# A change to a kernel

A Trainium2 kernel in Tile for eight cores. Each change is traced through the code before it is run; then its result is given, and at the end why.

## The inputs

From the reference program:

~~~python
D_MODEL = 2048
BATCH = 1
SEQ = 256
DEPTH = 1
N_META = 16
HEAD_DIM = 64
MIX_WIDTH = D_MODEL
RWKV_WIDTH = MIX_WIDTH // 2
SB_WIDTH = MIX_WIDTH - RWKV_WIDTH
RWKV_HEADS = RWKV_WIDTH // HEAD_DIM
SB_HEADS = SB_WIDTH // HEAD_DIM
DECAY_LORA = 64
ICLR_LORA = 64
GATE_LORA = 160
RWKV_COLS = 3 * RWKV_WIDTH + DECAY_LORA + ICLR_LORA + GATE_LORA
SB_COLS = 3 * SB_WIDTH
IN_COLS = RWKV_COLS + SB_COLS
D_FF = ((8 * D_MODEL // 3 + 255) // 256) * 256
CONV_WIDTH = 3
SB_BLOCK = 128
DEEPNORM_ALPHA = (2.0 * DEPTH) ** 0.25
DEEPNORM_BETA = (8.0 * DEPTH) ** -0.25
LN_EPS = 1e-5
GN_EPS = 64e-5
RMS_EPS = 1e-6
kernel_name = "hymba_rwkv7_stickbreak_deepnorm_convffn"
_first_inputs = setup_float32
_narrow_inputs = setup_float32
~~~

## The kernel

This version passes the check below. Parts that the changes do not touch are left out, as marked.

~~~python
import math
import ml_dtypes
import numpy as np
import concourse.bass as bass
import concourse.tile as tile
from concourse import mybir
AF = mybir.ActivationFunctionType
OP = mybir.AluOpType
BF = mybir.dt.bfloat16
F32 = mybir.dt.float32
GR = [list(range(8))]
T = 272
# ... lines 13 to 15 left out
LAM = math.exp(-0.5)
CH = [(0, 96), (96, 192), (192, 272)]
# ... lines 18 to 28 left out
class _Consts:
    def __init__(self):
        self.cols, self.off, self.n = [], {}, 0
    def add(self, name, a):
        b = np.zeros((128, a.shape[1]), np.float32)
        b[: a.shape[0]] = a
        self.off[name] = (self.n, a.shape[1])
        self.cols.append(b)
        self.n += a.shape[1]
    def table(self):
        return np.concatenate(self.cols, axis=1)
def _consts():
    i = np.arange(128)
    c = _Consts()
    blk = (i[:, None] // 64 == i[None, :] // 64).astype(np.float32)
    c.add("blk", blk)
    c.add("cen", np.eye(128) - blk / 64)
    c.add("blk64", blk / 64)
    c.add("ntri", -(i[:, None] >= i[None, :]).astype(np.float32))
    c.add("nones", -np.ones((128, 128)))
# ... lines 49 to 58 stand in the diff
    for p in range(128):
        for t in range(2):
            sel[p, t * 32 + 2 * (p % 16) + t] = 1
    c.add("sel", sel)
    f = _Consts()
    f.add("avg8", (i[:, None] // 8 == i[None, :] // 8) / 8.0)
    f.add("avg4", (i[:, None] % 32 == i[None, :] % 32) / 4.0)
    f.add("ones", np.ones((128, 128)))
    return c, f
def kernel(tc, ins, outs):
    _kernel(tc, ins, outs)
def _kernel(tc, ins, outs, dbg=None):
    nc = tc.nc
    V, S, G, P = nc.vector, nc.scalar, nc.gpsimd, nc.tensor
    out = outs[0]
    cb, cf = _consts()
    tab = nc.inline_tensor(cb.table().astype(ml_dtypes.bfloat16), name="ctab")
    tabf = nc.inline_tensor(cf.table().astype(np.float32), name="ftab")
    with tc.sbuf_pool(name="sb", bufs=1) as pool, tc.psum_pool(name="ps", bufs=1) as pp, tc.manual_schedule():
        def sb(name, shape, dt=BF, tag=None, bufs=None):
# ... lines 79 to 86 stand in the diff
        pid = nc.sync.partition_id()
        pidv = nc.vector.partition_id()
        pidg = nc.gpsimd.partition_id()
        X01 = sb("X01", [128, 2, 2048], tag="xf", bufs=1)
        x0, x1 = X01[:, 0, :], X01[:, 1, :]
        nc.sync.dma_start(out=x0, in_=ins["x"][0, 0:128, :])
        nc.sync.dma_start(out=x1, in_=ins["x"][0, 128:256, :])
        xm = sb("xm", [128, 256])
        rA, rB, rC, rD = sb("rA", [32, 128]), sb("rB", [32, 128]), sb("rC", [64, 128]), sb("rD", [32, 128])
        nc.scalar.dma_start(out=xm[:], in_=ins["meta_tokens"][:, :].rearrange("t (c f) -> (t c) f", f=256))
        nc.scalar.dma_start(out=rA[0:16, :], in_=ins["emb_ln_g"][:].rearrange("(k p) -> k p", p=128))
        nc.scalar.dma_start(out=rA[16:32, :], in_=ins["emb_ln_b"][:].rearrange("(k p) -> k p", p=128))
        CF = sb("cf", [128, cf.n], F32)
        nc.scalar.dma_start(out=CF[:], in_=tabf[:, :])
        S.preload_act_table_set("natural_log_exp_and_others")
        w_in = ins["w_in"][0]
        wl = sb("wl", [128, 16, 288], tag="wl", bufs=1)
        nc.sync.dma_start(out=wl[:], in_=w_in[:, 3072:3360].rearrange("(k p) n -> p k n", p=128))
        W = {}
        Wall = sb("Wall", [128, 6, 16, 128], tag="big", bufs=1)
        CB = sb("cb", [128, cb.n])
# ... lines 108 to 114 stand in the diff
        G.memset(ident, 1.0)
        G.affine_select(ident, ident, [[1, 128]], OP.is_equal, 0.0, base=0, channel_multiplier=-1)
        V.memset(rB[:], 0.0)
        V.memset(rC[:], 0.0)
        V.memset(rD[:], 0.0)
        eps = sb("eps", [128, 4], F32)
        V.memset(eps[:, 0:1], 1e-5)
        V.memset(eps[:, 1:2], 64e-5)
        V.memset(eps[:, 2:3], 1e-6)
        V.memset(eps[:, 3:4], 8 * math.log(2.0))
        mu = ins["rwkv_mu"]
        w2a2 = sb("w2a2", [128, 128])
        G.dma_start(out=rB[0:3, :], in_=mu[0, 0:3072].rearrange("(k c) -> k c", c=1024)[:, bass.ds(pidg * 128, 128)])
        G.dma_start(out=rB[3:5, :], in_=mu[0, 3072:3328].rearrange("(k p) -> k p", p=128))
        for r, n in ((5, "rwkv_w0"), (6, "rwkv_a0"), (7, "rwkv_k_k"), (8, "rwkv_k_a")):
            G.dma_start(out=rB[r:r + 1, :], in_=ins[n][0:1, :])
        G.dma_start(out=w2a2[0:64, :], in_=ins["rwkv_w2"][0])
        G.dma_start(out=w2a2[64:128, :], in_=ins["rwkv_a2"][0])
        nc.sync.dma_start(out=CB[:], in_=tab[:, :])
        G.memset(Wall[0:1, 0, 0, 0:1], 0.0)
# ... lines 135 to 137 left out
        loadw("sq", 3360)
        loadw("sk", 4384)
        loadw("sv", 5408)
        nc.sync.dma_start(out=rD[0:1, :], in_=ins["rwkv_r_k"][0:1, :, :].rearrange("a h d -> a (h d)"))
        for r, n in ((1, "rwkv_gn_g"), (2, "rwkv_gn_b"), (3, "sb_norm_g")):
            nc.sync.dma_start(out=rD[r:r + 1, :], in_=ins[n][0:1, :])
        nc.sync.dma_start(out=rD[4:5, 0:32], in_=mu[0:1, 3328:3360])
# ... lines 145 to 154 left out
        nc.sync.dma_start(out=rC[0:16, :], in_=ins["ln1_g"][0, :].rearrange("(k p) -> k p", p=128))
        nc.sync.dma_start(out=rC[16:32, :], in_=ins["ln1_b"][0, :].rearrange("(k p) -> k p", p=128))
        for i in range(3):
            nc.sync.dma_start(out=rC[32 + 6 * i: 37 + 6 * i, :], in_=ins["ffn_conv_w"][0, i, 0:640].rearrange("(k p) -> k p", p=128))
            nc.sync.dma_start(out=rC[37 + 6 * i: 38 + 6 * i, 0:64], in_=ins["ffn_conv_w"][0, i:i + 1, 640:704])
        nc.sync.dma_start(out=rC[50:55, :], in_=ins["ffn_conv_b"][0, 0:640].rearrange("(k p) -> k p", p=128))
        nc.sync.dma_start(out=rC[55:56, 0:64], in_=ins["ffn_conv_b"][0:1, 640:704])
        nc.sync.dma_start(out=rC[56:58, :], in_=ins["ln1_g"][0, bass.ds(pid * 256, 256)].rearrange("(k p) -> k p", p=128))
        st = sb("st", [128, 9, 6], F32)
        mv = sb("mv", [128, 3, 2], F32)
        rstd = sb("rstd", [128, 3], F32)
        nmr = sb("nmr", [128, 3], F32)
        def rs_nm(i):
            S.activation(rstd[:, i:i + 1], mv[:, i, 1:2], AF.Ln, bias=eps[:, 0:1])
            S.activation(rstd[:, i:i + 1], rstd[:, i:i + 1], AF.Exp, scale=-0.5)
        def nrm(i, ap):
# ... lines 171 to 180 stand in the diff
            V.bn_stats(st[:, c, :], x0[:, 512 * c:512 * c + 512])
        V.bn_aggr(mv[:, 0, :], st[:, 0:4, :])
        rs_nm(0)
        junk = hT[:].rearrange("p k t -> p (k t)")[:, 0:1024]
        ac = sb("ac", [128, 2], F32)
        S.activation(junk, x1[:, 1024:2048], AF.Identity, scale=1.0 / 2048, accum_out=ac[:, 0:1])
        S.activation(junk, x1[:, 1024:2048], AF.Square, scale=2048.0 ** -0.5, accum_out=ac[:, 1:2])
        for c in range(2):
            V.bn_stats(st[:, 4 + c, :], x1[:, 512 * c:512 * c + 512])
        V.bn_aggr(mv[:, 1, :], st[:, 4:6, :])
        V.bn_stats(st[:, 8, :], xm[:])
        V.bn_aggr(mv[:, 2, :], st[:, 8:9, :])
# ... lines 193 to 201 stand in the diff
        V.scalar_tensor_tensor(e1[:, 0:1], mv[:, 1, 0:1], mv[:, 1, 0:1], mv[:, 1, 1:2], OP.mult, OP.add)
        V.scalar_tensor_tensor(mv[:, 1, 0:1], mv[:, 1, 0:1], 0.5, ac[:, 0:1], OP.mult, OP.add)
        V.scalar_tensor_tensor(e1[:, 1:2], e1[:, 0:1], 0.5, ac[:, 1:2], OP.mult, OP.add)
# ... lines 205 to 215 stand in the diff
        V.tensor_tensor(mm2[:], mv[:, 2, 0:1], mv[:, 2, 0:1], OP.mult)
        V.tensor_tensor(mv[:, 2, 1:2], mp[:, 1:2], mm2[:], OP.subtract)
        rs_nm(2)
        S.preload_act_table_set("sigmoid_and_others")
        nrm(1, x1)
# ... lines 221 to 515 stand in the diff
                else:
# ... lines 517 to 524 stand in the diff
        pc = ps()
        P.matmul(pc[:, 0:T], lhsT=C("cen"), rhs=yb[:], start=True, stop=True)
        ysq = sb("ysq", [128, T])
        S.activation(ysq[:], pc[:, 0:T], AF.Square)
        pv = ps()
        P.matmul(pv[:, 0:T], lhsT=C("blk64"), rhs=ysq[:], start=True, stop=True)
        grs = sb("grs", [128, T], F32, "q2", 1)
        S.activation(grs[:], pv[:, 0:T], AF.Ln, bias=eps[:, 1:2])
        S.activation(grs[:], grs[:], AF.Exp, scale=-0.5)
        gt = sb("gt", [128, T], F32, "q3", 1)
        V.scalar_tensor_tensor(gt[:], pc[:, 0:T], colD[:, 1:2], grs[:], OP.mult, OP.mult)
        V.scalar_tensor_tensor(gt[:], gt[:], colD[:, 2:3], bon[:], OP.add, OP.add)
        V.tensor_tensor(yrw[:], gt[:, T0:T], gg[:, T0:T], OP.mult)
        dump("yrw", yrw[:])
        ES = sb("ES", [128, 2, 8, N1], tag="es", bufs=1)
        esb, erw = ES[:, 0], ES[:, 1]
        def allgather(dst, src, pat="R p f -> S p R f"):
            with tc.collective(replica_groups=GR, shared_outs=[dst], sems=1) as cc:
                (r,) = cc.sems
                inc = cc.remote_dma_broadcast_einops(dst, src, remote_sem=r, repeat=pat)
# ... lines 545 to 551 left out
        wd = sb("wd", [128, 6, 2048], tag="big", bufs=1)
# ... lines 553 to 555 left out
        for n in ("ln1_g", "ln1_b", "ln2_g", "ln2_b"):
            bc[n] = sb("bc_" + n, [128, 512])
            for g in range(4):
                nc.sync.dma_start(out=bc[n][32 * g:32 * g + 32, :], in_=ins[n][0:1, 512 * g:512 * g + 512].broadcast_to([32, 512]))
        U = sb("U", [128, 8, 2, N1 + 2], tag="wl", bufs=1)
        V.tensor_copy(U[:, :, :, N1:N1 + 1], colC[:, 0:16].rearrange("p (r m) -> p r m", m=2).unsqueeze(3))
        V.tensor_copy(U[:, :, :, N1 + 1:N1 + 2], colC[:, 16:32].rearrange("p (r m) -> p r m", m=2).unsqueeze(3))
        ub, uq, ug = sb("ub", [128, 2, N1]), sb("uq", [128, 2, N1]), sb("ug", [128, 2, N1])
        hown = sb("hown", [128, 2, N1])
        V.tensor_copy(hown[:], hT[:, bass.ds(pidv * 2, 2), T0:T])
        for m in range(2):
            a = ps()
            for k in list(range(8, 16)) + list(range(8)):
                src = erw[:, k, :] if k < 8 else esb[:, k - 8, :]
                P.matmul(a[:, 0:N1], lhsT=wo[:, k, 128 * m:128 * m + 128], rhs=src, start=k == 8, stop=k == 7)
            V.scalar_tensor_tensor(ub[:, m, :], hown[:, m, :], ALPHA, a[:, 0:N1], OP.mult, OP.add)
            S.activation(uq[:, m, :], ub[:, m, :], AF.Square)
            V.tensor_scalar(ug[:, m, :], ub[:, m, :], colC[:, 56 + m:57 + m], None, OP.mult)
# ... lines 574 to 576 left out
        for i, t in enumerate((ub, uq)):
# ... lines 578 to 580 left out
            S.copy(strow[:, i * N1:(i + 1) * N1], a[0:1, 0:N1])
# ... lines 582 to 587 left out
        mean, rs1, mr1 = sb("mean", [128, T], F32, "q5", 1)[:, 0:N1], sb("rs1", [128, T], F32, "q6", 1)[:, 0:N1], sb("mr1", [128, T], F32, "q7", 1)[:, 0:N1]
        S.mul(mean[:], p1[:, 0:N1], 1.0 / 2048)
        S.activation(mr1[:], mean[:], AF.Square)
        V.scalar_tensor_tensor(rs1[:], p2[:, 0:N1], 1.0 / 2048, mr1[:], OP.mult, OP.subtract)
        V.tensor_scalar(rs1[:], rs1[:], 0.0, 1e-5, OP.max, OP.add)
        S.activation(rs1[:], rs1[:], AF.Ln)
        S.activation(rs1[:], rs1[:], AF.Exp, scale=-0.5)
# ... lines 595 to 601 left out
        pr = ps()
        for z in range(2):
            P.matmul(pr[:, z:z + 1], lhsT=ro[:, z].rearrange("p g t -> p (g t)"), rhs=Cf("ones")[0:1, 0:1], start=True, stop=True)
        rsc = sb("rsc", [128, 2], F32)
        V.tensor_copy(rsc[:, 0:1], pr[:, 0:1])
        V.tensor_scalar(rsc[:, 1:2], pr[:, 1:2], -ALPHA, None, OP.mult)
        pr = ps()
        for g in range(4):
            for j in range(4):
                P.matmul(pr[32 * g:32 * g + 32, 128 * j:128 * j + 128], lhsT=uo[:, 4 * g + j, :], rhs=ident, start=True, stop=True)
        res = sb("res", [128, 512], F32)
        V.tensor_scalar(res[:], pr[:], rsc[:, 0:1], ALPHA, OP.mult, OP.mult)
# ... lines 614 to 617 left out
        cw = lambda i, t: colC[:, 32 + 6 * i + t: 33 + 6 * i + t]
        V.tensor_tensor(wsum[:], colC[:, 32:38], colC[:, 38:44], OP.add)
        V.tensor_tensor(wsum[:], wsum[:], colC[:, 44:50], OP.add)
        act = sb("act", [128, 6, 256])
        Uk = U[:].rearrange("p r m f -> p (r m) f")
        def up(lo):
            a = ps()
            for k in range(16):
                P.matmul(a[:, 0:N1 + 2], lhsT=wu[:, k, lo:lo + 128], rhs=Uk[:, k, :], start=k == 0, stop=k == 15)
            return a
        for t in (5, 0, 1, 2, 3, 4):
# ... lines 629 to 631 left out
            go, vo = slice(0, n), (slice(64, 128) if t == 5 else slice(0, 128))
            cc_ = sb("cc%d" % t, [128, 4], F32)
            V.tensor_scalar(cc_[0:n, 0:1], pg_[go, N1:N1 + 1], -1.0, None, OP.mult)
            V.scalar_tensor_tensor(cc_[0:n, 1:2], pg_[go, N1 + 1:N1 + 2], wsum[0:n, t:t + 1], colC[0:n, 50 + t:51 + t], OP.mult, OP.add)
            V.tensor_scalar(cc_[0:n, 2:3], pv_[vo, N1:N1 + 1], -1.0, None, OP.mult)
            V.tensor_copy(cc_[0:n, 3:4], pv_[vo, N1 + 1:N1 + 2])
            gt_ = sb("gt%d" % t, [128, N1], F32, "fgt", 2)
            V.tensor_tensor(gt_[0:n], pg_[go, 0:N1], rs1[0:n], OP.mult)
            V.scalar_tensor_tensor(gt_[0:n], mr1[0:n], cc_[0:n, 0:1], gt_[0:n], OP.mult, OP.add)
            sv_ = sb("sv%d" % t, [128, 256], F32, "fsv", 2)
            S.activation(sv_[0:n], gt_[0:n, 0:256], AF.Copy, scale=cw(0, t)[0:n])
            V.scalar_tensor_tensor(sv_[0:n], gt_[0:n, 1:257], cw(1, t)[0:n], sv_[0:n], OP.mult, OP.add)
            V.scalar_tensor_tensor(sv_[0:n], gt_[0:n, 2:258], cw(2, t)[0:n], sv_[0:n], OP.mult, OP.add)
            sl_ = sb("sl%d" % t, [128, 256], F32, "fsl", 2)
            S.activation(sl_[0:n], sv_[0:n], AF.Silu, bias=cc_[0:n, 1:2])
            vt_ = sb("vt%d" % t, [128, 256], F32, "fvt", 2)
# ... lines 648 to 655 left out
        sel = C("sel").rearrange("p (t m) -> p t m", t=2)
        PA = sb("PA", [128, 4, 2, 512], tag="hT", bufs=1)
        RE = sb("RE", [128, 4, 2, 512], tag="es", bufs=1)
        for j in range(4):
            part, recv = PA[:, j], RE[:, j]
            for t in range(2):
                a = ps()
                for i, k in enumerate((5, 0, 1, 2, 3, 4)):
                    n = 64 if k == 5 else 128
                    P.matmul(a[:], lhsT=av[0:n, k, t], rhs=wv[0:n, k, j], start=i == 0, stop=i == 5)
                (V.tensor_copy if t else S.copy)(part[:, t, :], a[:])
            with tc.collective(replica_groups=GR, shared_outs=[recv], sems=1) as cc:
                (r,) = cc.sems
                inc = cc.remote_dma_broadcast_einops(recv, part, remote_sem=r, rearrange="R (S i) t c -> S (R i) t c", sizes={"S": 8, "i": 16})
# ... lines 670 to 683 left out
        V.scalar_tensor_tensor(f4[:, 2:3], f4[:, 0:1], f4[:, 0:1], f4[:, 1:2], OP.mult, OP.subtract)
# ... lines 685 to 696 left out
~~~

## The check

Each version is built for the chip and then run in the instruction-level simulator with its race detector on. The run must end, and the outputs must be finite and agree with the reference within bounds. A version can fail by a data race, a semaphore race, a deadlock, NaN or inf, wrong values, a read of memory that it has not written, or a refusal by the build. The simulator fills memory that was never written with NaN and refuses most reads of bytes that still belong to an earlier tile. Tile gives a tile its slot at its first write; tiles of one tag take their slots in the order in which the code first writes them, while other ready work may be reordered; a deadlock over slots is found when the kernel is built.

## Change 1, to the kernel above

~~~diff
--- before.py
+++ after.py
@@ -49,10 +49,11 @@
     s = np.arange(96)
     su = (s[:, None] < s[None, :]).astype(np.float32)
     iu = (s[:, None] <= s[None, :]).astype(np.float32)
-    c.add("m4", np.concatenate([-su, iu, su, iu], axis=1))
     off = lambda m: ((s[:, None] // (2 * m) == s[None, :] // (2 * m)) & (s[:, None] // m % 2 == 1) & (s[None, :] // m % 2 == 0)).astype(np.float32)
-    c.add("nm1", -off(1))
-    c.add("m1t", off(1).T)
+    c.add("m2", np.concatenate([-su, -off(1)], axis=1))
+    c.add("m3", np.concatenate([iu, su, iu], axis=1))
+    c.add("lv1t", off(1).T + np.eye(96))
+    c.add("id4", np.concatenate([np.eye(96)] * 4, axis=1))
     for m in (2, 4, 8, 16, 32, 64):
         c.add("lv%d" % m, off(m) + np.eye(96))
     sel = np.zeros((128, 64))
@@ -79,8 +80,8 @@
             if tag is None:
                 return pool.tile(shape, dt, name=name)
             return pool.tile(shape, dt, name=name, tag=tag, bufs=bufs)
-        def ps(shape=(128, 512), dt=F32, tag="ps", bufs=4):
-            return pp.tile(list(shape), dt, name=tag, tag=tag, bufs=bufs)
+        def ps(shape=(128, 512), dt=F32, tag="ps"):
+            return pp.tile(list(shape), dt, name=tag, tag=tag, bufs={"ps": 4, "pz": 3, "pj": 1}[tag])
         def dump(name, ap):
             if dbg is not None and name in dbg:
                 nc.sync.dma_start(out=dbg[name][:], in_=ap)
@@ -108,7 +109,7 @@
         def loadw(n, o):
             W[n] = Wall[:, len(W)]
             nc.sync.dma_start(out=W[n], in_=w_in[:, bass.ds(pid * 128 + o, 128)].rearrange("(k p) n -> p k n", p=128))
-        C = lambda n: CB[:, cb.off[n][0]: cb.off[n][0] + cb.off[n][1]]
+        C = lambda n: CB[0:96 if n[0] in "ml" else 128, cb.off[n][0]: cb.off[n][0] + cb.off[n][1]]
         Cf = lambda n: CF[:, cf.off[n][0]: cf.off[n][0] + cf.off[n][1]]
         idt = sb("idt", [128, 128])
         ident = idt[:]
@@ -171,10 +172,16 @@
             V.scalar_tensor_tensor(nmr[:, i:i + 1], mv[:, i, 0:1], -1.0, rstd[:, i:i + 1], OP.mult, OP.mult)
             V.tensor_scalar(ap, ap, rstd[:, i:i + 1], nmr[:, i:i + 1], OP.mult, OP.add)
         hT = sb("hT", [128, 16, T], tag="hT", bufs=1)
+        TP = 288
         cs = sb("cs", [128, 290], F32)
+        sg = sb("sg", [128, TP], F32)
+        km, rm = sb("km", [128, TP], F32), sb("rm", [128, TP], F32)
+        rn, aa = sb("rn", [128, TP], F32, "q1", 1), sb("aa", [128, TP], F32)
+        vm = sb("vm", [128, TP])
+        for t_ in (sg, km, rm, rn, aa, vm):
+            G.memset(t_[:, T:TP], 0.0)
         V.memset(cs[:, 0:1], 0.0)
-        V.memset(cs[:, T + 1:290], 0.0)
-        wm = ps(tag="pz", bufs=2)
+        wm = ps(tag="pj")
         for i in range(12):
             P.matmul(wm[:], lhsT=ident, rhs=x0[:, 512 * (i % 4):512 * (i % 4) + 512], start=True, stop=True)
         for c in range(4):
@@ -193,9 +200,9 @@
         me = sb("me", [128, 2], F32)
         V.tensor_copy(me[:, 0:1], mv[:, 2, 0:1])
         V.scalar_tensor_tensor(me[:, 1:2], mv[:, 2, 0:1], mv[:, 2, 0:1], mv[:, 2, 1:2], OP.mult, OP.add)
-        mp = ps(tag="pz", bufs=2)
+        mp = ps(tag="pj")
         P.matmul(mp[:, 0:2], lhsT=Cf("avg8"), rhs=me[:], start=True, stop=True)
-        rp = ps([128, 1024], BF, "pz", 2)
+        rp = ps([128, 1024], BF, "pz")
         P.transpose(rp[:, 0:32], rA[:], ident[0:32, 0:32])
         nrm(0, x0)
         e1 = sb("e1", [128, 2], F32)
@@ -205,11 +212,12 @@
         V.scalar_tensor_tensor(e1[:, 0:1], mv[:, 1, 0:1], mv[:, 1, 0:1], e1[:, 1:2], OP.mult, OP.subtract)
         V.tensor_scalar(mv[:, 1, 1:2], e1[:, 0:1], -1.0, 0.0, OP.mult, OP.max)
         rs_nm(1)
+        KT = ((0, 3), (3, 6), (6, 9), (9, 13), (13, 16))
         pts = []
-        for k4 in range(4):
-            pt = ps([128, 4, 256], BF, "ps", 4)
-            for kk in range(4):
-                P.transpose(pt[:, kk, 0:128], x0[:, 512 * k4 + 128 * kk:512 * k4 + 128 * kk + 128], ident)
+        for i, (k0, k1) in enumerate(KT):
+            pt = ps([128, 4, 256], BF, "ps" if i < 4 else "pz")
+            for k in range(k0, k1):
+                P.transpose(pt[:, k - k0, 0:128], x0[:, 128 * k:128 * k + 128], ident)
             pts.append(pt)
         mm2 = sb("mm2", [128, 1], F32)
         V.tensor_copy(mv[:, 2, 0:1], mp[:, 0:1])
@@ -221,295 +229,337 @@
         colA = sb("colA", [128, 32], F32)
         V.tensor_copy(colA[:], rp[:, 0:32])
         nrm(2, xm[:])
-        pm = ps([128, 1024], BF, "pz", 2)
+        pm = ps([128, 1024], BF, "pz")
         for h in range(2):
             P.transpose(pm[:, 128 * h:128 * h + 128], xm[:, 128 * h:128 * h + 128], ident)
         hm = sb("hm", [128, 2, 8, 16], F32)
         gv = colA[:, 0:16].rearrange("p (c h) -> p h c", h=2)
         bv = colA[:, 16:32].rearrange("p (c h) -> p h c", h=2)
-        for k4 in range(4):
-            pt = pts[k4]
-            for kk in range(4):
-                k = 4 * k4 + kk
-                P.transpose(pt[:, kk, 128:256], x1[:, 128 * k:128 * k + 128], ident)
-            for kk in range(4):
-                k = 4 * k4 + kk
-                if k % 2 == 0 or k == 15:
-                    V.tensor_scalar(hT[:, k, 16:T], pt[:, kk, :], colA[:, k:k + 1], colA[:, 16 + k:17 + k], OP.mult, OP.add)
+        for h in range(2):
+            V.tensor_tensor(hm[:, h], pm[:, 128 * h:128 * h + 128].rearrange("p (t c) -> p c t", c=8), gv[:, h, :].unsqueeze(2).broadcast_to([128, 8, 16]), OP.mult)
+            G.tensor_tensor(hT[:, h::2, 0:16], hm[:, h], bv[:, h, :].unsqueeze(2).broadcast_to([128, 8, 16]), OP.add)
+        for i, (k0, k1) in enumerate(KT):
+            pt = pts[i]
+            for k in range(k0, k1):
+                P.transpose(pt[:, k - k0, 128:256], x1[:, 128 * k:128 * k + 128], ident)
+        for i, (k0, k1) in enumerate(KT):
+            pt = pts[i]
+            for k in range(k0, k1):
+                if i % 2 == 0:
+                    V.tensor_scalar(hT[:, k, 16:T], pt[:, k - k0, :], colA[:, k:k + 1], colA[:, 16 + k:17 + k], OP.mult, OP.add)
                 else:
-                    S.activation(hT[:, k, 16:T], pt[:, kk, :], AF.Identity, bias=colA[:, 16 + k:17 + k], scale=colA[:, k:k + 1])
-            if k4 == 1:
-                for h in range(2):
-                    V.tensor_tensor(hm[:, h], pm[:, 128 * h:128 * h + 128].rearrange("p (t c) -> p c t", c=8), gv[:, h, :].unsqueeze(2).broadcast_to([128, 8, 16]), OP.mult)
-                    G.tensor_tensor(hT[:, h::2, 0:16], hm[:, h], bv[:, h, :].unsqueeze(2).broadcast_to([128, 8, 16]), OP.add)
+                    S.activation(hT[:, k, 16:T], pt[:, k - k0, :], AF.Identity, bias=colA[:, 16 + k:17 + k], scale=colA[:, k:k + 1])
         dump("hT", hT[:])
-        rp2 = ps([128, 1024], BF, "pz", 2)
+        rp2 = ps([128, 1024], BF, "pj")
         P.transpose(rp2[:, 0:32], rB[:], ident[0:32, 0:32])
         colB = sb("colB", [128, 32], F32)
         V.tensor_copy(colB[:], rp2[:, 0:32])
         omm = sb("omm", [128, 8], F32)
         V.tensor_scalar(omm[:, 0:5], colB[:, 0:5], -1.0, 1.0, OP.mult, OP.add)
         V.tensor_scalar(omm[:, 6:7], colB[:, 8:9], -1.0, 1.0, OP.mult, OP.add)
-        def projg(a, w, lo, n):
-            for k in range(16):
+        colD = sb("colD", [128, 32], F32)
+        colC = sb("colC", [128, 64], F32)
+        def proj(a, w, lo, n, ks=range(16)):
+            for k in ks:
                 P.matmul(a[0:n, 0:T], lhsT=w[:, k, lo:lo + n], rhs=hT[:, k, :], start=k == 0, stop=k == 15)
-                if k % 4 == 3:
-                    yield
-        def proj(w, lo, n):
-            a = ps()
-            for _ in projg(a, w, lo, n):
-                pass
             return a
-        colD = sb("colD", [128, 32], F32)
-        def mix(a, i, n, name):
-            t = sb(name, [128, T], F32, {"l1": "q1", "l2": "q2", "l3": "q3"}.get(name), 1)
+        def mixa(t, a, i, n, eng):
+            if eng == "act":
+                S.activation(t[0:n, 0:T], a[0:n, 0:T], AF.Identity, scale=omm[0:n, i:i + 1])
+            else:
+                V.tensor_scalar(t[0:n, 0:T], a[0:n, 0:T], omm[0:n, i:i + 1], None, OP.mult)
+        def mixb(t, a, i, n, o=None):
+            o = t if o is None else o
             m = colB[0:n, i:i + 1] if i < 5 else colD[0:n, 4:5]
-            S.activation(t[0:n, :], a[0:n, 0:T], AF.Identity, scale=omm[0:n, i:i + 1])
-            V.scalar_tensor_tensor(t[0:n, 1:T], a[0:n, 0:T - 1], m, t[0:n, 1:T], OP.mult, OP.add)
-            return t
+            V.scalar_tensor_tensor(o[0:n, 1:T], a[0:n, 0:T - 1], m, t[0:n, 1:T], OP.mult, OP.add)
         yrw = sb("yrw", [128, N1])
         ysb = sb("ysb", [128, N1])
         gg = sb("gg", [128, T])
-        colC = sb("colC", [128, 64], F32)
-        ST = [(0, 128), (128, 256), (256, 272)]
-        def side():
-            a = ps([128, 1024], BF, "pz", 2)
-            P.transpose(a[:, 0:32], rD[:], ident[0:32, 0:32])
-            V.tensor_copy(colD[:], a[:, 0:32])
-            V.tensor_scalar(omm[:, 5:6], colD[:, 4:5], -1.0, 1.0, OP.mult, OP.add)
-            qT, kT = sb("qT", [128, T]), sb("kT", [128, T])
-            a = ps(tag="pz", bufs=2)
-            yield from projg(a, W["sq"], 0, 128)
-            S.mul(qT[:], a[:, 0:T], 0.125)
-            a = ps(tag="pz", bufs=2)
-            yield from projg(a, W["sk"], 0, 128)
-            S.copy(kT[:], a[:, 0:T])
-            vt = sb("vt", [128, 3, 128])
-            for i, (s0, s1) in enumerate(ST):
-                a = ps(tag="pz", bufs=2)
-                for k in range(16):
-                    P.matmul(a[0:s1 - s0, 0:128], lhsT=hT[:, k, s0:s1], rhs=W["sv"][:, k, :], start=k == 0, stop=k == 15)
-                    if k % 8 == 7:
-                        yield
-                S.copy(vt[0:s1 - s0, i, :], a[0:s1 - s0, 0:128])
-            lg = sb("lg", [128, 2, T])
-            for j, (lo, n) in enumerate(((128, 128), (256, 32))):
-                a = ps(tag="pz", bufs=2)
-                yield from projg(a, wl, lo, n)
-                t = mix(a, 4 + j, n, "l%d" % (2 + j))
-                G.tensor_scalar(t[0:n], t[0:n], -1.0, 40.0, OP.mult, OP.min)
-                yield
-                S.activation(t[0:n], t[0:n], AF.Exp)
-                S.activation(t[0:n], t[0:n], AF.Ln, bias=1.0)
-                S.activation(lg[0:n, j, :], t[0:n], AF.Exp, scale=-1.0)
-                yield
-            a = ps(tag="pz", bufs=2)
+        qT, kT = sb("qT", [128, T]), sb("kT", [128, T])
+        vt = sb("vt", [128, 3, 128])
+        lg = sb("lg", [128, 2, T])
+        VK = (0, 128, 144)
+        def projs():
+            yield
+            for i in range(3):
+                a = ps(tag="pj")
+                for j in range(0, 16, 8):
+                    for k in range(j, j + 8):
+                        P.matmul(a[:, 0:128], lhsT=hT[:, k, VK[i]:VK[i] + 128], rhs=W["sv"][:, k, :], start=k == 0, stop=k == 15)
+                    yield
+                S.copy(vt[:, i, :], a[:, 0:128])
+            a = ps(tag="pj")
+            for j in range(0, 16, 4):
+                proj(a, wl, 128, 128, range(j, j + 4))
+                yield
+            t = sb("l2", [128, T], F32, "l2", 1)
+            mixa(t, a, 4, 128, "act")
+            mixb(t, a, 4, 128)
+            yield
+            G.tensor_scalar(t[:], t[:], -1.0, 40.0, OP.mult, OP.min)
+            a = ps(tag="pj")
+            for j in range(0, 16, 4):
+                proj(a, wl, 256, 32, range(j, j + 4))
+                yield
+                if j == 0:
+                    S.activation(t[:], t[:], AF.Exp)
+                if j == 4:
+                    S.activation(t[:], t[:], AF.Ln, bias=1.0)
+                if j == 8:
+                    S.activation(lg[:, 0, :], t[:], AF.Exp, scale=-1.0)
+            t = sb("l3", [32, T], F32, "l3", 1)
+            mixa(t, a, 5, 32, "act")
+            mixb(t, a, 5, 32)
+            yield
+            G.tensor_scalar(t[:], t[:], -1.0, 40.0, OP.mult, OP.min)
+            yield
+            S.activation(t[:], t[:], AF.Exp)
+            S.activation(t[:], t[:], AF.Ln, bias=1.0)
+            S.activation(lg[0:32, 1, :], t[:], AF.Exp, scale=-1.0)
+            a = ps([128, 1024], BF, "pj")
+            P.transpose(a[:, 0:64], rC[:], ident[0:64, 0:64])
+            yield
+            S.copy(colC[:], a[:, 0:64])
+            a = ps(tag="pj")
             P.matmul(a[:, 0:T], lhsT=g2[:, 0, :], rhs=lg[:, 0, :], start=True, stop=False)
             P.matmul(a[:, 0:T], lhsT=g2[0:32, 1, :], rhs=lg[0:32, 1, :], start=False, stop=True)
+            yield
             S.copy(gg[:], a[:, 0:T])
-            a = ps([128, 1024], BF, "pz", 2)
-            P.transpose(a[:, 0:64], rC[:], ident[0:64, 0:64])
-            S.copy(colC[:], a[:, 0:64])
-            yield
-            po = ps(tag="po", bufs=1)
-            for h in range(2):
-                d = slice(64 * h, 64 * h + 64)
-                SP = []
-                for i, (s0, s1) in enumerate(ST):
-                    m, n = s1 - s0, T - s0
-                    z = ps(tag="pz", bufs=2)
-                    P.matmul(z[0:m, 0:n], lhsT=kT[d, s0:s1], rhs=qT[d, s0:T], start=True, stop=True)
-                    e = sb("e%d%d" % (h, i), [128, T], F32, "e", 2)
-                    S.activation(e[0:m, 0:n], z[0:m, 0:n], AF.Abs)
-                    S.activation(e[0:m, 0:n], e[0:m, 0:n], AF.Exp, scale=-1.0)
-                    S.activation(e[0:m, 0:n], e[0:m, 0:n], AF.Ln, bias=1.0)
-                    sp = sb("sp%d%d" % (h, i), [128, T])
-                    V.scalar_tensor_tensor(sp[0:m, 0:n], z[0:m, 0:n], 0.0, e[0:m, 0:n], OP.max, OP.add)
-                    G.affine_select(sp[0:m, 0:m], sp[0:m, 0:m], [[1, m]], OP.is_gt, 0.0, base=0, channel_multiplier=-1)
-                    SP.append(sp)
-                    yield
-                AT = []
-                for i, (s0, s1) in enumerate(ST):
-                    m, n = s1 - s0, T - s0
-                    z = ps(tag="pz", bufs=2)
-                    P.matmul(z[0:m, 0:n], lhsT=kT[d, s0:s1], rhs=qT[d, s0:T], start=True, stop=False)
-                    P.matmul(z[0:m, 0:n], lhsT=C("ntri")[0:m, 0:m], rhs=SP[i][0:m, 0:n], start=False, stop=i == 2)
-                    for j in range(i + 1, 3):
-                        j0, j1 = ST[j]
-                        P.matmul(z[0:m, j0 - s0:n], lhsT=C("nones")[0:j1 - j0, 0:m], rhs=SP[j][0:j1 - j0, 0:T - j0], start=False, stop=j == 2)
-                    at = sb("at%d%d" % (h, i), [128, T], BF, "at", 3)
-                    S.activation(at[0:m, 0:n], z[0:m, 0:n], AF.Exp)
-                    G.affine_select(at[0:m, 0:m], at[0:m, 0:m], [[1, m]], OP.is_gt, 0.0, base=0, channel_multiplier=-1)
-                    AT.append(at)
-                    yield
-                for i, (s0, s1) in enumerate(ST):
-                    m, n = s1 - s0, T - s0
-                    P.matmul(po[d, s0:T], lhsT=vt[0:m, i, d], rhs=AT[i][0:m, 0:n], start=i == 0, stop=i == 2)
+        def attn():
+            HD = (slice(0, 64), slice(64, 128))
+            z, e, s0, A0 = [], [], [], []
+            W1 = T + 160
+            def scores(d, st):
+                a = ps(tag="pz")
+                P.matmul(a[:, 0:T], lhsT=kT[d, 0:128], rhs=qT[d, :], start=True, stop=False)
+                P.matmul(a[:, T:T + 144], lhsT=kT[d, 128:256], rhs=qT[d, 128:T], start=False, stop=False)
+                P.matmul(a[:, T + 144:W1], lhsT=kT[d, 144:272], rhs=qT[d, 256:T], start=False, stop=st)
+                return a
+            def mask(t):
+                for o in (0, T):
+                    G.affine_select(t[:, o:o + 128], t[:, o:o + 128], [[1, 128]], OP.is_gt, 0.0, base=0, channel_multiplier=-1)
+                l = t[:, T + 144:W1]
+                G.affine_select(l, l, [[1, 16]], OP.is_gt, 0.0, base=112, channel_multiplier=-1)
+                G.affine_select(l, l, [[0, 16]], OP.is_ge, 0.0, base=-112, channel_multiplier=1)
+            for h in range(2):
+                z.append(scores(HD[h], True))
+                e.append(sb("e%d" % h, [128, W1], F32, "fgt", 2))
+                s0.append(sb("s0%d" % h, [128, W1], BF, "fsv", 2))
+                A0.append(sb("a0%d" % h, [128, W1], BF, "fsl", 2))
+            yield
+            for h in range(2):
+                V.tensor_scalar(e[h][:], z[h][:, 0:W1], 40.0, None, OP.min)
+                yield
+            for h in range(2):
+                S.activation(e[h][:], e[h][:], AF.Exp)
+                yield
+                S.activation(e[h][:], e[h][:], AF.Ln, bias=1.0)
+                yield
+            for h in range(2):
+                V.tensor_tensor(s0[h][:], z[h][:, 0:W1], e[h][:], OP.max)
+                yield
+                mask(s0[h])
+            yield
+            Z = []
+            for h in range(2):
+                a = scores(HD[h], False)
+                s1, s2 = s0[h][:, T:T + 144], s0[h][:, T + 144:W1]
+                P.matmul(a[:, 0:T], lhsT=C("ntri"), rhs=s0[h][:, 0:T], start=False, stop=False)
+                P.matmul(a[:, 128:T], lhsT=C("nones"), rhs=s1, start=False, stop=False)
+                P.matmul(a[:, 256:T], lhsT=C("nones"), rhs=s2, start=False, stop=False)
+                P.matmul(a[:, T:W1], lhsT=C("ntri"), rhs=s0[h][:, T:W1], start=False, stop=False)
+                P.matmul(a[:, T + 128:T + 144], lhsT=C("nones"), rhs=s2, start=False, stop=True)
+                Z.append(a)
+                yield
+            for h in range(2):
+                S.activation(A0[h][:], Z[h][:, 0:W1], AF.Exp)
+                yield
+                mask(A0[h])
+            yield
+            po = ps(tag="pz")
+            for h in range(2):
+                d = HD[h]
+                P.matmul(po[d, 0:T], lhsT=vt[:, 0, d], rhs=A0[h][:, 0:T], start=True, stop=False)
+                P.matmul(po[d, 128:T], lhsT=vt[:, 1, d], rhs=A0[h][:, T:T + 144], start=False, stop=False)
+                P.matmul(po[d, 256:T], lhsT=vt[:, 2, d], rhs=A0[h][:, T + 144:W1], start=False, stop=True)
                 yield
             osq = sb("osq", [128, T])
             S.activation(osq[:], po[:, 0:T], AF.Square)
             yield
-            pv = ps(tag="pz", bufs=2)
+            pv = ps(tag="pz")
             P.matmul(pv[:, 0:T], lhsT=C("blk64"), rhs=osq[:], start=True, stop=True)
+            yield
             ors = sb("ors", [128, T], F32)
             S.activation(ors[:], pv[:, 0:T], AF.Ln, bias=eps[:, 2:3])
             S.activation(ors[:], ors[:], AF.Exp, scale=-0.5)
+            yield
             V.scalar_tensor_tensor(ysb[:], po[:, T0:T], colD[:, 3:4], ors[:, T0:T], OP.mult, OP.mult)
             dump("ysb", ysb[:])
-        sg_ = side()
-        def pump(n=1):
-            for _ in range(n):
-                next(sg_, None)
-        l1 = mix(proj(wl, 0, 128), 3, 128, "l1")
+        sproj, sattn = projs(), attn()
+        def pump(which="ab"):
+            if "a" in which:
+                next(sproj, None)
+            if "b" in which:
+                next(sattn, None)
+        l1 = sb("l1", [128, T], F32, "q2", 1)
+        a1 = proj(ps(), wl, 0, 128)
+        mixa(l1, a1, 3, 128, "act")
+        mixb(l1, a1, 3, 128)
         la = sb("la", [128, T])
         S.activation(la[0:64, :], l1[0:64, :], AF.Tanh)
-        V.tensor_copy(la[64:128, :], l1[64:128, :])
-        ak = proj(W["k"], 0, 128)
-        km = mix(ak, 1, 128, "km")
+        G.tensor_copy(la[64:128, :], l1[64:128, :])
+        ak = proj(ps(), W["k"], 0, 128)
+        px = ps(tag="pz")
+        P.matmul(px[:, 0:T], lhsT=w2a2[0:64, :], rhs=la[0:64, :], start=True, stop=True)
+        S.activation(sg[:, 0:T], px[:, 0:T], AF.Sigmoid, bias=colB[:, 5:6])
+        pa = ps(tag="pz")
+        P.matmul(pa[:, 0:T], lhsT=w2a2[64:128, :], rhs=la[64:128, :], start=True, stop=True)
+        S.activation(aa[:, 0:T], pa[:, 0:T], AF.Sigmoid, bias=colB[:, 6:7])
+        mixa(km, ak, 1, 128, "dve")
+        mixb(km, ak, 1, 128)
         ksq = sb("ksq", [128, T])
-        S.activation(ksq[:], km[:], AF.Square, scale=colB[:, 7:8])
-        px = ps()
-        P.matmul(px[:, 0:T], lhsT=w2a2[0:64, :], rhs=la[0:64, :], start=True, stop=True)
-        sg = sb("sg", [128, T], F32)
-        S.activation(sg[:], px[:, 0:T], AF.Sigmoid, bias=colB[:, 5:6])
-        pa = ps()
-        P.matmul(pa[:, 0:T], lhsT=w2a2[64:128, :], rhs=la[64:128, :], start=True, stop=True)
-        aa = sb("aa", [128, T], F32)
-        S.activation(aa[:], pa[:, 0:T], AF.Sigmoid, bias=colB[:, 6:7])
+        S.activation(ksq[:], km[:, 0:T], AF.Square, scale=colB[:, 7:8])
         S.preload_act_table_set("natural_log_exp_and_others")
-        NC = 3
-        V.tensor_tensor_scan(cs[:, 1:T + 1], sg[:], sg[:], 0.0, OP.add, OP.bypass)
-        mid = sb("mid", [128, 4], F32)
-        for c, (a, b) in enumerate(CH):
-            V.tensor_copy(mid[:, c:c + 1], cs[:, (a + b) // 2:(a + b) // 2 + 1])
-        csm = sb("csm", [128, 2, 288], F32)
-        mb = mid[:, 0:3].unsqueeze(2).broadcast_to([128, 3, 96])
-        V.tensor_tensor(csm[:, 1, :].rearrange("p (c t) -> p c t", c=3), cs[:, 1:289].rearrange("p (c t) -> p c t", c=3), mb, OP.subtract)
-        V.tensor_tensor(csm[:, 0, :].rearrange("p (c t) -> p c t", c=3), cs[:, 0:288].rearrange("p (c t) -> p c t", c=3), mb, OP.subtract)
+        ar = proj(ps(), W["r"], 0, 128)
+        pk = ps(tag="pz")
+        P.matmul(pk[:, 0:T], lhsT=C("blk"), rhs=ksq[:], start=True, stop=True)
+        V.tensor_tensor_scan(cs[:, 1:TP + 1], sg[:], sg[:], 0.0, OP.add, OP.bypass)
+        E = sb("E", [128, 3, 97], F32)
+        csm = sb("csm", [128, 3, 97], F32)
+        for c in range(3):
+            V.tensor_scalar(csm[:, c, :], cs[:, 96 * c:96 * c + 97], cs[:, 96 * c + 48:96 * c + 49], None, OP.subtract)
         ff = sb("ff", [128, 2], F32)
-        V.tensor_tensor(ff[:], mid[:, 1:3], mid[:, 0:2], OP.subtract)
-        Ew, Ei, Ep = sb("Ew", [128, T], F32, "q5", 1), sb("Ei", [128, T], F32, "q6", 1), sb("Ep", [128, T], F32, "q7", 1)
-        S.activation(Ei[:], csm[:, 1, 0:T], AF.Exp, scale=LAM)
-        S.activation(Ep[:], csm[:, 0, 0:T], AF.Exp, scale=-LAM)
-        S.activation(Ew[:], csm[:, 1, 0:T], AF.Exp, scale=-LAM)
+        V.tensor_tensor(ff[:], cs[:, 144:241:96], cs[:, 48:145:96], OP.subtract)
+        V.tensor_scalar(rn[:, 0:T], pk[:, 0:T], 1e-24, 65536.0, OP.max, OP.mult)
+        t1 = sb("t1", [128, TP], F32)
+        G.tensor_scalar(t1[:], aa[:], colB[:, 8:9], omm[:, 6:7], OP.mult, OP.add)
+        kp = sb("kp", [128, TP], F32)
+        G.tensor_tensor(kp[:], km[:], t1[:], OP.mult)
+        Ei = sb("Ei", [128, 3, 96], F32)
+        S.activation(Ei[:], csm[:, :, 1:97], AF.Exp, scale=LAM)
+        S.activation(rn[:, 0:T], rn[:, 0:T], AF.Ln)
+        S.activation(rn[:, 0:T], rn[:, 0:T], AF.Exp, scale=-0.5, bias=eps[:, 3:4])
+        S.activation(E[:], csm[:], AF.Exp, scale=-LAM)
         S.activation(ff[:], ff[:], AF.Exp, scale=-LAM)
-        ar = proj(W["r"], 0, 128)
-        pk = ps()
-        P.matmul(pk[:, 0:T], lhsT=C("blk"), rhs=ksq[:], start=True, stop=True)
-        rn = sb("rn", [128, T], F32, "q1", 1)
-        V.tensor_scalar(rn[:], pk[:, 0:T], 1e-24, 65536.0, OP.max, OP.mult)
-        S.activation(rn[:], rn[:], AF.Ln)
-        S.activation(rn[:], rn[:], AF.Exp, scale=-0.5, bias=eps[:, 3:4])
-        t1 = sb("t1", [128, T], F32)
-        G.tensor_scalar(t1[:], aa[:], colB[:, 8:9], omm[:, 6:7], OP.mult, OP.add)
-        kp = sb("kp", [128, T], F32)
-        G.tensor_tensor(kp[:], km[:], t1[:], OP.mult)
-        rm = mix(ar, 0, 128, "rm")
-        kkn = sb("kkn", [128, T], F32)
-        KR = sb("KR", [128, 2, T])
-        BK = sb("BK", [128, 2, T])
+        mixa(rm, ar, 0, 128, "act")
+        r3 = lambda ap: ap.rearrange("p (c t) -> p c t", c=3)
+        G.tensor_tensor(r3(aa[:]), r3(aa[:]), Ei[:], OP.mult)
+        kkn = sb("kkn", [128, TP], F32)
+        KR = sb("KR", [128, 2, TP])
+        BK = sb("BK", [128, 2, TP])
         V.scalar_tensor_tensor(kkn[:], km[:], colB[:, 7:8], rn[:], OP.mult, OP.mult)
-        V.tensor_tensor(KR[:, 0, :], kkn[:], Ep[:], OP.mult)
-        V.tensor_tensor(aa[:], aa[:], Ei[:], OP.mult)
+        V.tensor_tensor(r3(KR[:, 0, :]), r3(kkn[:]), E[:, :, 0:96], OP.mult)
         V.tensor_tensor(BK[:, 0, :], kkn[:], aa[:], OP.mult)
-        V.tensor_tensor(KR[:, 1, :], rm[:], Ew[:], OP.mult)
-        V.tensor_tensor(BK[:, 1, :], kp[:], Ei[:], OP.mult)
-        av_ = proj(W["v"], 0, 128)
-        vm32 = mix(av_, 2, 128, "vm32")
-        vm = sb("vm", [128, T])
-        G.tensor_copy(vm[:], vm32[:])
+        mixb(rm, ar, 0, 128)
+        V.tensor_tensor(r3(KR[:, 1, :]), r3(rm[:]), E[:, :, 1:97], OP.mult)
+        G.tensor_tensor(r3(BK[:, 1, :]), r3(kp[:]), Ei[:], OP.mult)
+        av_ = proj(ps(), W["v"], 0, 128)
+        vm32 = sb("vm32", [128, T], F32)
+        mixa(vm32, av_, 2, 128, "act")
+        mixb(vm32, av_, 2, 128, vm)
+        G.tensor_copy(vm[:, 0:1], vm32[:, 0:1])
         rk = sb("rk", [128, T])
-        G.tensor_tensor(rk[:], rm[:], kp[:], OP.mult)
-        pump(8)
-        m4 = C("m4")
-        GA, X, NI, TK = [], [], [], []
-        for c, (a, b) in enumerate(CH):
-            n = b - a
-            ga = sb("ga%d" % c, [96, 2, 4, 96])
-            xx = sb("xx%d" % c, [96, 2, 2, 96])
-            ni = sb("ni%d" % c, [96, 2, 96])
+        G.tensor_tensor(rk[:], rm[:, 0:T], kp[:, 0:T], OP.mult)
+        aq = proj(ps(tag="pj"), W["sq"], 0, 128)
+        S.mul(qT[:], aq[:, 0:T], 0.125)
+        ask = proj(ps(tag="pj"), W["sk"], 0, 128)
+        S.copy(kT[:], ask[:, 0:T])
+        NH = 96
+        CS = [(0, 96), (96, 192), (192, 288)]
+        GA, XN, XT, NI, TK = [], [], [], [], []
+        for c, (a, b) in enumerate(CS):
+            nx = sb("nx%d" % c, [96, 2, 2, 96])
+            xt_ = sb("xt%d" % c, [96, 2, 96])
             for h in range(2):
                 d = slice(64 * h, 64 * h + 64)
                 pq = ps()
-                P.matmul(pq[0:n, 0:2 * n], lhsT=BK[d, 0, a:b], rhs=KR[d, :, a:b], start=True, stop=True)
-                P.matmul(pq[0:n, 2 * n:4 * n], lhsT=BK[d, 1, a:b], rhs=KR[d, :, a:b], start=True, stop=True)
-                V.tensor_tensor(ga[0:n, h, :, 0:n], pq[0:n, 0:4 * n].rearrange("p (g t) -> p g t", g=4), m4[0:n].rearrange("p (g t) -> p g t", g=4)[:, :, 0:n], OP.mult)
-                pc = ps()
-                P.matmul(pc[0:n, 0:n], lhsT=KR[d, 0, a:b], rhs=BK[d, 0, a:b], start=True, stop=True)
-                V.tensor_tensor(xx[0:n, h, 0, 0:n], pc[0:n, 0:n], C("nm1")[0:n, 0:n], OP.mult)
-            idb = ident[0:n, 0:n].unsqueeze(1).broadcast_to([n, 2, n])
-            V.tensor_tensor(xx[0:n, :, 1, 0:n], ga[0:n, :, 0, 0:n], C("m1t")[0:n, 0:n].unsqueeze(1).broadcast_to([n, 2, n]), OP.mult)
-            for z in range(2):
-                G.tensor_tensor(xx[0:n, :, z, 0:n], xx[0:n, :, z, 0:n], idb, OP.add)
-            G.tensor_tensor(ni[0:n, :, 0:n], ga[0:n, :, 0, 0:n], idb, OP.add)
-            GA.append(ga); X.append(xx); NI.append(ni)
-            pump(2)
-        for c, (a, b) in enumerate(CH):
-            n = b - a
+                P.matmul(pq[0:96, 0:96], lhsT=BK[d, 0, a:b], rhs=KR[d, 0, a:b], start=True, stop=True)
+                P.matmul(pq[0:96, 96:192], lhsT=KR[d, 0, a:b], rhs=BK[d, 0, a:b], start=True, stop=True)
+                V.tensor_tensor(nx[:, h].rearrange("p s t -> p (s t)"), pq[0:96, 0:192], C("m2"), OP.mult)
+            nf = nx[:].rearrange("p h s t -> p (h s) t")
+            if c == 0:
+                V.tensor_tensor(nf, nf, C("id4")[0:96].rearrange("p (s t) -> p s t", s=4), OP.add)
+            else:
+                G.affine_select(nf, nf, [[0, 4], [1, 96]], OP.not_equal, 1.0, base=0, channel_multiplier=-1)
+            V.tensor_tensor(xt_[:], nx[:, :, 0, :], C("lv1t").unsqueeze(1).broadcast_to([96, 2, 96]), OP.mult)
+            NI.append(nx[:, :, 0, :]); XN.append(nx[:, :, 1, :]); XT.append(xt_[:])
+            if c == 1:
+                pd = ps([128, 1024], BF, "pj")
+                P.transpose(pd[:, 0:32], rD[:], ident[0:32, 0:32])
+                S.copy(colD[:], pd[:, 0:32])
+                G.tensor_scalar(omm[:, 5:6], colD[:, 4:5], -1.0, 1.0, OP.mult, OP.add)
+            pump("b")
+        def gram2(c):
+            a, b = CS[c]
+            ga = sb("ga%d" % c, [96, 2, 3, 96])
+            for h in range(2):
+                d = slice(64 * h, 64 * h + 64)
+                pq = ps()
+                P.matmul(pq[0:96, 0:96], lhsT=BK[d, 0, a:b], rhs=KR[d, 1, a:b], start=True, stop=True)
+                P.matmul(pq[0:96, 96:288], lhsT=BK[d, 1, a:b], rhs=KR[d, :, a:b], start=True, stop=True)
+                V.tensor_tensor(ga[:, h].rearrange("p s t -> p (s t)"), pq[0:96, 0:288], C("m3"), OP.mult)
+            GA.append(ga)
+        def toks(c):
+            a, b = CS[c]
             pt = ps([128, 1024], BF)
-            P.transpose(pt[0:n, 0:128], vm[:, a:b], ident)
-            P.transpose(pt[0:n, 128:256], BK[:, 0, a:b], ident)
-            P.transpose(pt[0:n, 256:384], BK[:, 1, a:b], ident)
+            P.transpose(pt[0:96, 0:128], vm[:, a:b], ident)
+            P.transpose(pt[0:96, 128:256], BK[:, 0, a:b], ident)
+            P.transpose(pt[0:96, 256:384], BK[:, 1, a:b], ident)
             tk = sb("tk%d" % c, [96, 3, 128])
-            S.copy(tk[0:n].rearrange("p a b -> p (a b)"), pt[0:n, 0:384])
+            S.copy(tk[:].rearrange("p a b -> p (a b)"), pt[0:96, 0:384])
             TK.append(tk)
-        for m in (2, 4, 8, 16, 32, 64):
+        for li, m in enumerate((2, 4, 8, 16, 32, 64)):
             PB = []
-            for c, (a, b) in enumerate(CH):
-                n = b - a
+            for c in range(3):
                 pq = ps()
                 for h in range(2):
-                    P.matmul(pq[0:n, h * n:h * n + n], lhsT=NI[c][0:n, h, 0:n], rhs=X[c][0:n, h, 0, 0:n], start=True, stop=True)
+                    P.matmul(pq[0:96, h * 96:h * 96 + 96], lhsT=NI[c][:, h, :], rhs=XN[c][:, h, :], start=True, stop=True)
                 pbt = sb("pb%d_%d" % (m, c), [96, 2, 96], BF, "pb%d" % c, 2)
-                V.tensor_tensor(pbt[0:n, :, 0:n], pq[0:n, 0:2 * n].rearrange("p (h t) -> p h t", h=2), C("lv%d" % m)[0:n, 0:n].unsqueeze(1).broadcast_to([n, 2, n]), OP.mult)
+                V.tensor_tensor(pbt[:], pq[0:96, 0:192].rearrange("p (h t) -> p h t", h=2), C("lv%d" % m).unsqueeze(1).broadcast_to([96, 2, 96]), OP.mult)
                 PB.append(pbt)
-            pump(2)
-            for c, (a, b) in enumerate(CH):
-                n = b - a
+            pump("a")
+            for c in range(3):
                 pbt = PB[c]
                 pr = ps()
                 for h in range(2):
-                    P.matmul(pr[0:n, h * 2 * n:h * 2 * n + n], lhsT=X[c][0:n, h, 1, 0:n], rhs=pbt[0:n, h, 0:n], start=True, stop=True)
-                    P.matmul(pr[0:n, h * 2 * n + n:h * 2 * n + 2 * n], lhsT=pbt[0:n, h, 0:n], rhs=X[c][0:n, h, 1, 0:n], start=True, stop=True)
+                    P.matmul(pr[0:96, h * 192:h * 192 + 96], lhsT=XT[c][:, h, :], rhs=pbt[:, h, :], start=True, stop=True)
+                    P.matmul(pr[0:96, h * 192 + 96:h * 192 + 192], lhsT=pbt[:, h, :], rhs=XT[c][:, h, :], start=True, stop=True)
                 xn_ = sb("x%d_%d" % (m, c), [96, 2, 2, 96], BF, "xl%d" % c, 2)
-                src = pr[0:n, 0:4 * n].rearrange("p (h z t) -> p h z t", h=2, z=2)
-                (S.copy if c != 1 else V.tensor_copy)(xn_[0:n, :, :, 0:n], src)
-                X[c] = xn_
-            pump(2)
+                (S.copy if c != 1 else V.tensor_copy)(xn_[:].rearrange("p h z t -> p (h z t)"), pr[0:96, 0:384])
+                XN[c], XT[c] = xn_[:, :, 0, :], xn_[:, :, 1, :]
+            if li < 3:
+                toks(li)
+            elif li < 6:
+                gram2(li - 3)
+            pump("ab")
+            pump("b")
         rkw = sb("rkw", [128, 128])
         G.tensor_scalar(rkw[:], C("blk"), colD[:, 0:1], None, OP.mult)
         pb = ps()
         P.matmul(pb[:, 0:T], lhsT=rkw[:], rhs=rk[:], start=True, stop=True)
         bon = sb("bon", [128, T], F32)
-        V.tensor_tensor(bon[:], pb[:, 0:T], vm32[:], OP.mult)
-        py = ps(tag="py", bufs=1)
+        V.tensor_tensor(bon[:], pb[:, 0:T], vm[:, 0:T], OP.mult)
+        py = ps(tag="pz")
         Sst = None
-        for c, (a, b) in enumerate(CH):
-            n = b - a
+        for c, (a, b) in enumerate(CS):
             pr = ps()
             for h in range(2):
                 d = slice(64 * h, 64 * h + 64)
-                P.matmul(pr[0:n, d], lhsT=GA[c][0:n, h, 2, 0:n], rhs=TK[c][0:n, 0, d], start=h == 0, stop=c == 0 and h == 1)
+                P.matmul(pr[0:96, d], lhsT=GA[c][:, h, 1, :], rhs=TK[c][:, 0, d], start=h == 0, stop=c == 0 and h == 1)
             if c:
-                P.matmul(pr[0:n, 0:128], lhsT=KR[:, 0, a:b], rhs=Sst[:], start=False, stop=True)
+                P.matmul(pr[0:96, 0:128], lhsT=KR[:, 0, a:b], rhs=Sst[:], start=False, stop=True)
             rh = sb("rh%d" % c, [96, 128])
-            V.tensor_copy(rh[0:n, :], pr[0:n, 0:128])
+            V.tensor_copy(rh[:], pr[0:96, 0:128])
             pu = ps()
             for h in range(2):
                 d = slice(64 * h, 64 * h + 64)
-                P.matmul(pu[0:n, d], lhsT=X[c][0:n, h, 1, 0:n], rhs=rh[0:n, d], start=True, stop=True)
+                P.matmul(pu[0:96, d], lhsT=XT[c][:, h, :], rhs=rh[:, d], start=True, stop=True)
             u = sb("u%d" % c, [96, 128])
-            V.tensor_scalar(u[0:n, :], pu[0:n, 0:128], -1.0, None, OP.mult)
-            for h in range(2):
-                d = slice(64 * h, 64 * h + 64)
-                P.matmul(py[d, a:b], lhsT=TK[c][0:n, 0, d], rhs=GA[c][0:n, h, 3, 0:n], start=True, stop=False)
-                P.matmul(py[d, a:b], lhsT=u[0:n, d], rhs=GA[c][0:n, h, 1, 0:n], start=False, stop=c == 0)
-            if c:
-                P.matmul(py[:, a:b], lhsT=Sst[:], rhs=KR[:, 1, a:b], start=False, stop=True)
+            V.tensor_scalar(u[:], pu[0:96, 0:128], -1.0, None, OP.mult)
             if c < 2:
                 pS = ps()
-                P.matmul(pS[:, 0:128], lhsT=TK[c][0:n, 2, :], rhs=TK[c][0:n, 0, :], start=True, stop=False)
-                P.matmul(pS[:, 0:128], lhsT=TK[c][0:n, 1, :], rhs=u[0:n, :], start=False, stop=True)
+                P.matmul(pS[:, 0:128], lhsT=TK[c][:, 2, :], rhs=TK[c][:, 0, :], start=True, stop=False)
+                P.matmul(pS[:, 0:128], lhsT=TK[c][:, 1, :], rhs=u[:], start=False, stop=True)
                 s2 = sb("S%d" % c, [128, 128])
                 if c == 0:
                     V.scalar_tensor_tensor(s2[:], pS[:, 0:128], ff[:, 0:1], C("blk"), OP.mult, OP.mult)
@@ -517,8 +567,17 @@
                     sf = sb("sf", [128, 128], F32)
                     V.scalar_tensor_tensor(sf[:], pS[:, 0:128], ff[:, c:c + 1], C("blk"), OP.mult, OP.mult)
                     V.scalar_tensor_tensor(s2[:], Sst[:], ff[:, c:c + 1], sf[:], OP.mult, OP.add)
+            for h in range(2):
+                d = slice(64 * h, 64 * h + 64)
+                P.matmul(py[d, a:b], lhsT=TK[c][:, 0, d], rhs=GA[c][:, h, 2, :], start=True, stop=False)
+                P.matmul(py[d, a:b], lhsT=u[:, d], rhs=GA[c][:, h, 0, :], start=False, stop=c == 0)
+            if c:
+                P.matmul(py[:, a:b], lhsT=Sst[:], rhs=KR[:, 1, a:b], start=False, stop=True)
+            if c < 2:
                 Sst = s2
-        pump(100)
+            pump("ab")
+        for _ in range(60):
+            pump("ab")
         yb = sb("yb", [128, T])
         S.copy(yb[:], py[:, 0:T])
         dump("yb", yb[:])
~~~

### Trace

1. Hunks in order.
 - Constants: m4, nm1, m1t become m2 (192 columns), m3 (288), lv1t (96), id4 (384).
 - `ps`: tags "ps" 4, "pz" 3, "pj" 1; "po" and "py" go. `C` returns 96 rows for names starting with m or l.
 - sg, km, rm, rn, aa, vm widen to TP = 288 with G-written pads; `wm` and `mp` move to "pj".
 - x0/x1 transposes use five tiles (KT), the fifth on "pz".
 - Projections and attention become generators `projs` and `attn`; decay, Gram, level and chunk loops use uniform 96-token chunks.
 - State update precedes the `py` matmuls; 60 closing pumps.

2. Constants. Are the 96-row slices right? m2, m3, lv1t and lv* start with m or l; "id4" gets 128 rows and is cut by `C("id4")[0:96]`; ntri, nones, blk, blk64, cen, sel keep 128. `off` is defined before its use. Closed.

3. PSUM total: 4 + 3 + 1 = 8 banks of 2 KiB, the count the Trainium skill's PSUM page gives. Largest tiles: bf16 [128,4,256] is 2048 bytes; `W1` = 432 fp32 is 1728 bytes; `py` to column 288 is 1152 bytes. Each fits one bank.

4. Can early slots lock? On "pz", `rp`, `pts[4]` and `pm` are live together: three of three. On "ps", pts[0..3] fill four. `wm` has only matmuls, then `mp` takes "pj" and is read before `rp2`. All five pt tiles are read into hT before `a1` or `px` are written. KT widths 3,3,3,4,3 index at most 3 in a dimension of 4. Meta columns: feature 256c+128h+p is block 2c+h, matching `hT[:, h::2, 0:16]`. No lock.

5. Who writes the pads? `G.memset(t_[:, T:TP], 0.0)` covers columns 272..287 of all six tiles. Sigmoids, `mixa` and `rn` write 0:T. The scan writes cs 1..288 and `cs[:, 0:1]` is set; csm reads 96c..96c+96, last 192..288. Column 289 is never read. `vm` gets 1:T from `mixb`, column 0 from the G copy, and its pad. So kkn, kp, KR and BK pads are finite zeros.

6. Is the decay algebra unchanged? Midpoints are cs 48, 144, 240; `cs[:, 144:241:96]` is 144, 240 and `cs[:, 48:145:96]` is 48, 144, giving ff of width 2. E at 0:96 is the old Ep, at 1:97 the old Ew, and Ei uses 1:97. The exponents of E and Ei stay within 48·0.607, about 29, so fp32 holds them. `t1` reads aa before G overwrites it with aa·Ei; both are on G and in code order. Unchanged.

7. Gram tiles. m2 gives -su on BK0ᵀKR0 and -off(1) on KR0ᵀBK0. Diagonals are zero there, so adding id4 or filling 1.0 under `not_equal` both add the identity. xt = nx0·(off(1)ᵀ+I) equals the old masked part plus I. ga is now [iu, su, iu]; the chunk loop reads index 1 (old 2), 2 (old 3), 0 (old 1). Each use agrees.

8. Attention scores: one `start=True` covers columns 0:272, and the others use start=False on 272:416 and 416:432. Do these add stale data? By the PSUM page the first flag clears the whole bank's bits on the written quadrants; all 128 partitions are written, so untouched columns overwrite. In the second pass ntri and nones land where bits are set and add. Result: sound sums.

9. The third key window is 144:272, so its own rows are p ≥ 112. First mask: 112 - p + j > 0, key 144+p below query 256+j. Second: p - 112 ≥ 0, else 0. Rows p < 112 are zero in s0 and A0, so `vt[:, 2]` counts only tokens 256..271. nones offsets: s1 at 128:272, s2 at 256:272, s2 at T+128:T+144. All match the former blocks. Softplus is max(z, ln(1+exp(min(z,40)))), finite.

10. Does attn read before writers are emitted? "b" pumps: 3 in the Gram loop, 12 in levels, making 15. b1 scores; b2–b3 min; b4–b7 Exp/Ln; b8–b10 max and masks; b11–b12 Z; b13–b15 exponentials and masks; b16–b17 `po`. "a" pumps by the end of the levels: 12. a1 is the bare yield, a2–a7 the sv halves, and a8 emits the last `vt` copy. b16 follows, so vt precedes it. `qT`, `kT` are written before the Gram loop; `colD` and omm column 5 at c == 1, before `mixa` i = 5 and ysb.

11. Slots on "pz" over that span: z0, z1 live to b9; Z0 takes the third at b11, Z1 a freed one at b12; both are read by b14. `py` is first written in chunk 0 after b15, then `po` at b16, then `pv`: at most three, each earlier reader already emitted. On "pj", order is aq, ask, pd, then projs, whose next tile always follows the last reader of the former. "fgt", "fsv", "fsl" hold two attn tiles each and FFN follows.

12. py flags: chunk c starts columns a:b per head, clearing bits of finished chunks, whose data stay; head 0 and head 1 occupy different quadrants. The Sst matmul adds afterwards, and `Sst = s2` comes after that use. The sixty pumps exhaust both generators, so gg, colC, ysb exist before use.

13. Operand rules: G touches only SBUF tiles (hm, sg, s0, nx, l2, l3, omm and others); PSUM evacuations use V or S; `V.tensor_tensor(s0, z, e)` has one PSUM input. SBUF: the sp, e and at tiles removed (about 7 KB) roughly offset E, Ei, l2, l3, id4 and larger fgt. "l1" now holds "q2" until la, and grs comes much later. Tile name "e1" repeats, under a different tag; "ps" names repeat constantly already.

14. Forecast. No step ended in a fault. The riskiest new access is the packed score bank with one start flag; the first 128-partition `start=True` matmul over 0:T closes it, with the `base=-112` mask closing the overlapped third window. Left-out later lines may call `ps` too; they are not printed, so nothing rests on them. A pass is expected.

Verdict before the run: it passes the check (chance of passing: 82 in 100).

### Result

The version passed the check.

## Why change 1 passed

A near version read memory that it had not written, or went out of bounds:

~~~text
concourse.bass_interp.WorkerFailure: Worker process crashed during simulation: 1 (exit code 1), 2 (exit code 1), 3 (exit code 1), 4 (exit code 1), 5 (exit code 1), 6 (exit code 1), 7 (exit code 1), 8 (exit code 1)
Worker 1 raised RuntimeError: Attempt to read data for sbuf tensor vt_331 (id: 49) accessed memory that's uninitialized
(The other workers' errors are in this exception's `raised`, and on stderr.)
~~~

From that version to this one (the hunks that bear on the fault; 3 others are left out):

~~~diff
--- before.py
+++ after.py
@@ -284,4 +282,11 @@
         def projs():
             yield
+            for i in range(3):
+                a = ps(tag="pj")
+                for j in range(0, 16, 8):
+                    for k in range(j, j + 8):
+                        P.matmul(a[:, 0:128], lhsT=hT[:, k, VK[i]:VK[i] + 128], rhs=W["sv"][:, k, :], start=k == 0, stop=k == 15)
+                    yield
+                S.copy(vt[:, i, :], a[:, 0:128])
             a = ps(tag="pj")
             for j in range(0, 16, 4):
@@ -308,17 +313,8 @@
             yield
             G.tensor_scalar(t[:], t[:], -1.0, 40.0, OP.mult, OP.min)
-            for i in range(3):
-                a = ps(tag="pj")
-                for j in range(0, 16, 8):
-                    for k in range(j, j + 8):
-                        P.matmul(a[:, 0:128], lhsT=hT[:, k, VK[i]:VK[i] + 128], rhs=W["sv"][:, k, :], start=k == 0, stop=k == 15)
-                    yield
-                S.copy(vt[:, i, :], a[:, 0:128])
-                if i == 0:
-                    S.activation(t[:], t[:], AF.Exp)
-                if i == 1:
-                    S.activation(t[:], t[:], AF.Ln, bias=1.0)
-                if i == 2:
-                    S.activation(lg[0:32, 1, :], t[:], AF.Exp, scale=-1.0)
+            yield
+            S.activation(t[:], t[:], AF.Exp)
+            S.activation(t[:], t[:], AF.Ln, bias=1.0)
+            S.activation(lg[0:32, 1, :], t[:], AF.Exp, scale=-1.0)
             a = ps([128, 1024], BF, "pj")
             P.transpose(a[:, 0:64], rC[:], ident[0:64, 0:64])
~~~

The easiest place to break is the attention output. In `attn`, the sixteenth "b" resume issues `P.matmul(po[d, 0:T], lhsT=vt[:, 0, d], ...)`, while `vt` is written by the other generator, `projs`. Only the order of resumes puts the write first.

By the end of the level loop the pumps have given 12 "a" and 15 "b" resumes (3 in the Gram loop, 12 in the levels). Chunk 0's `pump("ab")` then gives a13 and b16.

In this version the `vt` loop stands directly after the bare first `yield`. Resumes a2 to a7 issue the halves, and `S.copy(vt[:, i, :], a[:, 0:128])` runs in a4, a6 and a8. All three copies are in code before b16. `VK = (0, 128, 144)` makes each copy fill all 128 rows, so the full-height `lhsT` finds no unwritten bytes.

The near version kept that loop late in `projs`, after the `l3` work and before `colC` and `gg`: a12 and a13 issue the halves of window 0, and its copy comes only in a14, after b16. Its message, "sbuf tensor vt_331 ... uninitialized", names the tile. The counts assume that its undisplayed pumps are the same. The rule is the check's own, for a plain matmul operand such as `vt` here: a tile may not be read before the code has written it. The moved loop is what prevents that.

On a chip. No chip run of this version is shown, and a pass in the simulator leaves that open.

The trace in hindsight. Step 10 decided it: its counts of a8 for the last copy and b16 for the first `po` matmul recount correctly.

Step 4 is false in "`rp`, `pts[4]` and `pm` are live together": `V.tensor_copy(colA[:], rp[:, 0:32])`, the only reader of `rp`, precedes the first write of `pm`, so two hold unread data.

Step 6 is false for the third chunk in "E at 0:96 is the old Ep, at 1:97 the old Ew": the third midpoint moves from cs 232 to cs 240. `csm` and `ff` both use 240, so the shift cancels.

Step 14 names the packed score bank as riskiest; the near run points to the order of `vt` instead. The pass settles, in the simulator, the bank flags and the overlapped window's masks, and it settles the space sum left rough in step 13.

To carry over. When two generators are interleaved by counted pumps and one reads what the other writes, number the resumes of both and check that the last write is issued before the first read, especially after a block moves within one of them.
